# A change to a kernel

A Trainium2 kernel in raw Bass. Each change is traced through the code before it is run; then its result is given, and at the end why.

## The inputs

From the reference program:

~~~python
D_MODEL = 1024
BATCH = 1
SEQ = 1024
DEPTH = 2
N_MIXERS = 3
EPS = 1e-6
NEG_BIG = -1e30
POOL_WINDOWS = (2, 4, 8, 16)
POOL_WIDTH = 2 * D_MODEL
POOL_GROUP = POOL_WIDTH // len(POOL_WINDOWS)
ATT_GROUPS = ((128, 1), (512, 4), (2048, 16))
ATT_HEAD_DIM = 128
ATT_HEADS = D_MODEL // ATT_HEAD_DIM
ATT_WIDTH = ATT_HEADS * ATT_HEAD_DIM
ROPE_DIM = ATT_HEAD_DIM // 4
ROPE_THETA = 500000.0
RET_HEADS = 4
RET_QK_DIM = D_MODEL // RET_HEADS
RET_V_DIM = 2 * D_MODEL // RET_HEADS
RET_QK = RET_HEADS * RET_QK_DIM
RET_V = RET_HEADS * RET_V_DIM
RET_CHUNK = 128
RET_THETA = 10000.0
RET_DECAY_BASE = 5.0
N_POOL_LAYERS = len(range(0, DEPTH, N_MIXERS))
N_ATT_LAYERS = len(range(1, DEPTH, N_MIXERS))
N_RET_LAYERS = len(range(2, DEPTH, N_MIXERS))
kernel_name = "hybrid_pool_dilattn_retention_encoder"
F32 = jnp.float32
_drawn_inputs = setup_inputs
def setup_inputs(seed: int = 0) -> dict:
    key = jax.random.key(seed)
    ks = jax.random.split(key, 20)
    n_g = len(ATT_GROUPS)
    def dense(k, shape, fan_in):
        return jax.random.normal(k, shape, F32) * (fan_in ** -0.5)
    def gain(k, shape):
        return 1.0 + 0.02 * jax.random.normal(k, shape, F32)
    x = jax.random.normal(ks[0], (BATCH, SEQ, D_MODEL), F32)
    pool_norm = gain(ks[1], (N_POOL_LAYERS, D_MODEL))
    pool_w_in = dense(ks[2], (N_POOL_LAYERS, D_MODEL, 2 * POOL_WIDTH), D_MODEL)
    pool_w_group = dense(ks[3], (N_POOL_LAYERS, len(POOL_WINDOWS), POOL_GROUP, POOL_GROUP), POOL_GROUP)
    pool_scale = gain(ks[4], (N_POOL_LAYERS, POOL_WIDTH))
    pool_w_out = dense(ks[5], (N_POOL_LAYERS, POOL_WIDTH, D_MODEL), POOL_WIDTH)
    att_norm = gain(ks[6], (N_ATT_LAYERS, D_MODEL))
    att_w_in = dense(ks[7], (N_ATT_LAYERS, D_MODEL, 3 * n_g * ATT_WIDTH + ATT_WIDTH), D_MODEL)
    att_q_norm = gain(ks[8], (N_ATT_LAYERS, n_g, ATT_HEAD_DIM))
    att_k_norm = gain(ks[9], (N_ATT_LAYERS, n_g, ATT_HEAD_DIM))
    att_w_out = dense(ks[10], (N_ATT_LAYERS, ATT_WIDTH, D_MODEL), ATT_WIDTH)
    ret_norm = gain(ks[11], (N_RET_LAYERS, D_MODEL))
    ret_w_in = dense(ks[12], (N_RET_LAYERS, D_MODEL, 4 * RET_QK + 2 * RET_V), D_MODEL)
    ret_decay = (RET_DECAY_BASE + jnp.arange(RET_HEADS, dtype=F32))[None, None, :] \
        + 0.1 * jax.random.normal(ks[13], (N_RET_LAYERS, 2, RET_HEADS), F32)
    ret_w_out = dense(ks[14], (N_RET_LAYERS, RET_V, D_MODEL), RET_V)
    return {"x": x,
            "pool_norm": pool_norm, "pool_w_in": pool_w_in, "pool_w_group": pool_w_group,
            "pool_scale": pool_scale, "pool_w_out": pool_w_out,
            "att_norm": att_norm, "att_w_in": att_w_in, "att_q_norm": att_q_norm,
            "att_k_norm": att_k_norm, "att_w_out": att_w_out,
            "ret_norm": ret_norm, "ret_w_in": ret_w_in, "ret_decay": ret_decay, "ret_w_out": ret_w_out}
def setup_inputs(seed=0):
    import zlib
    import numpy as np
    out = dict(_drawn_inputs(seed))
    spreads = {}
    factors = {'pool_norm': 3.948,
     'pool_scale': 6.204,
     'att_norm': 8.0,
     'att_q_norm': 8.0,
     'att_k_norm': 8.0}
    for name, (base, spread) in spreads.items():
        noise = np.random.default_rng([zlib.crc32(name.encode()), seed]).standard_normal(out[name].shape)
        drawn = base * np.exp(spread * noise) if base else spread * noise
        out[name] = __import__('jax').numpy.asarray(drawn.astype(out[name].dtype))
    for name, factor in factors.items():
        out[name] = (out[name] * factor).astype(out[name].dtype)
    return out
~~~

## The kernel

This version passes the check below. Parts that the changes do not touch are left out, as marked.

~~~python
from contextlib import ExitStack
import concourse.bass as bass
from concourse import mybir
F32 = mybir.dt.float32
F32R = mybir.dt.float32r
I32 = mybir.dt.int32
ALU = mybir.AluOpType
ACT = mybir.ActivationFunctionType
AX_X = mybir.AxisListType.X
P = 128
EPS = 1e-6
ROPE = 32
SIDE = 64
STRIDE = (1, 4, 8)
WINDOWS = (2, 4, 8, 16)
PAD = 8
def encoder_program(nc, x, pool_norm, pool_w_in, pool_w_group, pool_scale, pool_w_out, att_norm, att_w_in,
                    att_q_norm, att_k_norm, att_w_out, ident_d, mask0_d, mask1_d, mask2_d, cos_d, sin_d,
                    edge_d, out):
    T, D = x.shape[1], x.shape[2]
    TB, KD = T // P, D // P
    PW = pool_w_out.shape[1]
    NG = len(WINDOWS)
    GB = PW // NG // P
    HD = P
    H = D // HD
    NA = len(STRIDE)
    HALF = 4
# ... lines 29 to 31 left out
    NCHUNK = (H // HALF) * NA
    Q, K, V = range(3)
    PARTS = (K, V, Q)
# ... lines 35 to 46 left out
    unit_of = {}
    def add(key, src, k, n):
        unit_of[key] = len(units)
# ... lines 50 to 71 left out
    UNITS0 = len(units)
# ... lines 73 to 83 left out
    NU = len(units)
    R0, R1, RAW = 4, 6, 2
    def slot(u):
        return u % R0 if u < UNITS0 else (u - UNITS0) % R1
    ctx = ExitStack()
    with ctx:
# ... lines 90 to 92 left out
        def sem(name):
            if name not in sems:
                sems[name] = ctx.enter_context(nc.semaphore(name))
            return sems[name]
        hTh = sb("hTh", [P, KD, TPAD], F32R)
        hTl = sb("hTl", [P, KD, TPAD], F32R)
        raw = sb("raw", [P, RAW, 1024], F32)
        ident = sb("ident", [P, P], F32)
        zero = sb("zero", [P, 1], F32)
# ... lines 102 to 107 left out
        with ExitStack() as l0:
            diff = sb("diff", [P, 2, GB, T], F32R, l0)
            diffh, diffl = diff[:, 0], diff[:, 1]
            w0 = sb("w0", [P, R0, 2, 1024], F32R, l0)
# ... lines 112 to 118 left out
        with ExitStack() as l1:
            w1 = sb("w1", [P, R1, 2, 1024], F32R, l1)
# ... lines 121 to 157 left out
        pair = [ctx.enter_context(nc.psum_tensor(f"pair{i}", [P, 1024], F32)) for i in range(4)]
        def bank(i):
            return pair[i // 2][:, 512 * (i % 2):512 * (i % 2) + 512]
        def wview(u, lo):
            src, k, n = units[u]
            t = w0 if u < UNITS0 else w1
# ... lines 164 to 170 stand in the diff
        xt_done, hhi_done, hlo_done, hpad_done = sem("xt_done"), sem("hhi_done"), sem("hlo_done"), sem("hpad_done")
        u_done, g_done, m_done, o_done = sem("u_done"), sem("g_done"), sem("m_done"), sem("o_done")
        u_copied, d_ready, dhi_done, diff_done = sem("u_copied"), sem("d_ready"), sem("dhi_done"), sem("diff_done")
        silu_done, z_ready, zhi_done, z_done, o_added = (sem("silu_done"), sem("z_ready"), sem("zhi_done"),
                                                         sem("z_done"), sem("o_added"))
        x1_out = sem("x1_out")
        acon_in, kpad_set, wcol_set = sem("acon_in"), sem("kpad_set"), sem("wcol_set")
        proj_done, qsq_done = sem("proj_done"), sem("qsq_done")
        qn_done, rope_done, qt_done, qkT_done, v_done = (sem("qn_done"), sem("rope_done"), sem("qt_done"),
                                                         sem("qkT_done"), sem("v_done"))
        s_done, masked, p_done, ptr_done, pt_ready, pv_done, u_evac = (
            sem("s_done"), sem("masked"), sem("p_done"), sem("ptr_done"), sem("pt_ready"), sem("pv_done"),
            sem("u_evac"))
        u_out = [sem("u_out0"), sem("u_out1")]
        stT_done, st_evac, st_out = sem("stT_done"), sem("st_evac"), sem("st_out")
        f_in, f_sub, f_exp, f_ready, f_out = sem("f_in"), sem("f_sub"), sem("f_exp"), sem("f_ready"), sem("f_out")
        uf_in, merged, o_out = [sem("uf_in0"), sem("uf_in1")], sem("merged"), sem("o_out")
        o_in = [sem(f"o_in{i}") for i in range(HALF)]
        yg_done, ysilu_done, y_ready, yhi_done, y_done = (sem("yg_done"), sem("ysilu_done"), sem("y_ready"),
                                                          sem("yhi_done"), sem("y_done"))
        z1_done, out_ready = sem("z1_done"), sem("out_ready")
        x1_in = [sem(f"x1_in{i}") for i in range(3)]
        out_sent = [sem(f"out_sent{i}") for i in range(3)]
        dve_step, table_loaded = sem("dve_step"), sem("table_loaded")
# ... lines 195 to 208 left out
        before = {}
# ... lines 210 to 223 left out
        def unit_released(u):
            key = key_of[u]
            kind, g = key[0], key[1]
            if kind == "U":
                return u_done, GB * g + key[2] + 1
            if kind == "G":
                return g_done, GB * g + key[2] + 1
            if kind == "M":
                return m_done, GB * g + 2 * key[2] + 2
            if kind == "O":
                return o_done, 2 * TB * g + TB * key[2] + TB
            if kind == "Y":
                return yg_done, g + 1
            n, i = (3 * g + PARTS.index(key[2]), key[3]) if kind == "A" else (3 * NCHUNK + g, key[2])
            if i < 3:
                return w_used, 3 * n + i + 1
            return (proj_done, TB * (n + 1)) if kind == "A" else (z1_done, TB * (g + 1))
# ... lines 241 to 258 left out
        def tile_at(t):
            return t // (3 * TB), PARTS[t // TB % 3], t % TB
        FIRST = (0, 1, 3, 4, 5, 6, 7)
        LEAD = 5
# ... lines 263 to 271 left out
        NT = NCHUNK * 3 * TB
        def attended(t):
            t -= 2
            if 0 <= t < NT and tile_at(t)[1] == Q:
                return TB * (t // (3 * TB)) + t % TB
            return None
        def slots(t):
            a, z = attended(t), attended(t - 1)
            for i in range(4):
                s = 4 * a + i if a is not None else None
                if s is not None:
                    first = 4 * TB * (a // TB)
                    yield s, s - 1 if s > first else None, s - 2 if s > first + 1 else None
                elif z is not None and i < 2:
                    yield None, 4 * z + 3 if i == 0 else None, 4 * z + 2 + i
                else:
# ... lines 288 to 294 stand in the diff
        merge_at = {v_steps[i]: m for m, i in enumerate((2, 5, TB, TB + 3, TB + 6, 2 * TB, 2 * TB + 3, 2 * TB + 6))}
# ... lines 296 to 302 left out
        def _(sp):
            def load_stats(half, groups):
                for g in groups:
                    sp.wait_ge(st_out, 16 * 2 * (NA * half + g + 1))
                    for s, t in enumerate((fm, fden)):
# ... lines 308 to 311 left out
                        for h in range(HALF):
                            src = st_d[g, s, HALF * half + h].rearrange("(r t j) -> t r j", r=STRIDE[g], t=TB)
                            dst = t[TB * h:TB * h + TB, g, :].rearrange("p (r j) -> p r j", r=STRIDE[g])
                            sp.dma_start(dst, src).then_inc(f_in, 16)
            def store_factors(half):
                sp.wait_ge(f_ready, half + 1)
# ... lines 318 to 320 left out
                sp.wait_ge(f_out, 16 * NA * (half + 1))
            def load_outputs(m):
                h, hf = m // 2, m % 2
                buf, arrived, _ = merge_buffer(m)
# ... lines 325 to 329 left out
                elif m == H:
                    for i in range(2):
                        sp.wait_ge(u_out[i], 16 * NCHUNK * TB // 2)
                elif m == H + 1:
                    sp.wait_ge(st_out, 16 * 2 * NCHUNK)
                else:
                    sp.wait_ge(merged, m - 1)
                for g in range(NA):
                    r = STRIDE[g]
                    src = u_d[g, h].rearrange("e (r f j) -> e r f j", r=r, f=2)[:, :, hf, :]
                    sp.dma_start(buf[:, g, :].rearrange("p (r j) -> p r j", r=r), src).then_inc(arrived, 16)
            def load_factors(m):
                h, hf = m // 2, m % 2
                buf, arrived, _ = merge_buffer(m)
                sp.dma_start(buf[:, NA:2 * NA, :],
                             f_d[:, h, 512 * hf:512 * hf + 512].unsqueeze(0).to_broadcast([P, NA, 512])).then_inc(arrived, 16)
# ... lines 346 to 348 left out
            def store_merged(m):
                h, hf = m // 2, m % 2
                sp.wait_ge(merged, m + 1)
                sp.dma_start(o_d[h, :, 512 * hf:512 * hf + 512], uf[:, 0, :]).then_inc(o_out, 16)
# ... lines 353 to 355 left out
            for u, (src, k, n) in enumerate(units):
# ... lines 357 to 363 stand in the diff
                    load_stats(0, range(NA))
                    store_factors(0)
                    load_merge(0)
                elif key == ("A", NA, Q, 1):
                    exchange(0)
                elif key == ("A", NA, Q, 3):
                    exchange(1)
                elif key == ("A", NA + 1, V, 3):
                    exchange(2)
                elif key == ("A", NA + 1, Q, 1):
                    exchange(3)
                elif key == ("A", NA + 1, Q, 3):
                    exchange(4)
                elif key == ("A", NA + 2, V, 3):
                    exchange(5)
                elif key == ("A", NA + 2, Q, 1):
                    exchange(6)
                elif key == ("A", NA + 2, Q, 3):
# ... lines 382 to 388 stand in the diff
                    store_factors(1)
                    load_factors(H)
# ... lines 391 to 427 stand in the diff
                nc.tensor.matmul(out, lh, rh, start=first, stop=False)
                nc.tensor.matmul(out, lh, rl, start=False, stop=False)
                return nc.tensor.matmul(out, ll, rh, start=False, stop=last)
            def transpose_x(layer, tb):
                n = layer * TB + tb
# ... lines 433 to 435 left out
                elif layer:
                    pe.wait_ge(*released(before["x"]))
                buf = (bufU, bufS)[tb % 2]
                for kd in range(KD):
                    last = nc.tensor.transpose(pair[3][:, kd * P:kd * P + P], buf[:, kd * P:kd * P + P], ident[:, :])
                last.then_inc(xt_done, 1)
            def features_by_tokens(u, pr, kdn, rh, rl, col=0):
                wh, wl = wview(u, False), wview(u, True)
                for kd in range(kdn):
                    for hf in range(2):
                        last = three(pair[pr][:, 512 * hf:512 * hf + 512], wh[:, kd, col:col + P],
                                     wl[:, kd, col:col + P], rh(kd, hf), rl(kd, hf), kd == 0, kd == kdn - 1)
                return last
# ... lines 449 to 453 left out
            for q in range(4):
                quarter = slice(256 * q, 256 * q + 256)
                for c in range(3):
# ... lines 457 to 463 stand in the diff
                                     hTl[:, kd, quarter], kd == 0, kd == KD - 1)
                    if q == 3:
                        last.then_inc(u_done, 1)
                    elif c < 2:
                        transpose_x(0, 2 * q + 2 + c)
            def output_part(g, po, tb, i):
                u, pr = unit_of[("O", g, po, i)], pair_of[("O", g, po, tb)]
                for hf in range(2):
                    features = slice(512 * hf, 512 * hf + 512)
                    last = three(pair[pr][:, features], zh[:, i, P * tb:P * tb + P], zl[:, i, P * tb:P * tb + P],
                                 wview(u, False)[:, 0, features], wview(u, True)[:, 0, features], i == 0, i == 1)
                return last
            X_AFTER = (3, 4, 5, 7)
            for n, job in enumerate(jobs):
# ... lines 478 to 481 left out
                kind, g = job[0], job[1]
# ... lines 483 to 495 stand in the diff
                else:
# ... lines 497 to 509 stand in the diff
                    output_part(g, po, tb, 1).then_inc(o_done, 1)
                    if (g, po) == (NG - 1, 1) and tb in X_AFTER:
                        transpose_x(1, X_AFTER.index(tb))
            def project(t, i):
                c, part, b = tile_at(t)
                u = unit_of[("A", c, part, i)]
                if i == 0 and t == TB:
                    pe.wait_ge(hpad_done, 2)
                if i == 0 and bank_before(t) >= 0:
                    cc, pp_, bb = tile_at(bank_before(t))
                    if pp_ == V:
                        pe.wait_ge(v_done, TB * cc + bb + 1)
# ... lines 522 to 528 stand in the diff
                                 wview(u, False)[:, k, :], wview(u, True)[:, k, :], kd == 0, kd == KD - 1)
                if i == 3:
                    last.then_inc(proj_done, 1)
                elif b == TB - 1:
                    last.then_inc(w_used, 1)
# ... lines 534 to 540 stand in the diff
                    last = three(bank(hf), wh[:, kd, :], wl[:, kd, :], tok(hTh)(kd, hf), tok(hTl)(kd, hf),
                                 kd == 0, kd == KD - 1)
                if (hf, i) == (1, 3):
                    last.then_inc(yg_done, 1)
            def transpose_qk(t):
                c, part, b = tile_at(t)
                n = qk_number(c, part, b)
# ... lines 548 to 550 left out
                if part == K and b == 1 and c:
                    pe.wait_ge(st_evac, c)
                for h in range(HALF):
                    last = nc.tensor.transpose(bank(2)[:, P * h:P * h + P], qn[:, n % 2, P * h:P * h + P], ident[:, :])
                last.then_inc(qt_done, 1)
            def scores(n):
                c, h, b = block_at(n)
                pe.wait_ge(qkT_done, qk_number(c, Q, b) + 1)
# ... lines 559 to 563 left out
            def transpose_p(n):
# ... lines 565 to 568 left out
                for i in range(key_cols(c % NA, b)[1] // P):
                    last = nc.tensor.transpose(bank(3 + n % 2)[:, P * i:P * i + P], pp[:, n % 2, P * i:P * i + P],
                                               ident[:, :])
                last.then_inc(ptr_done, 1)
            def values(n):
# ... lines 574 to 580 left out
                for i, v in enumerate(vb):
                    last = nc.tensor.matmul(bank(7)[:, P * h:P * h + P], vv[:, v, HD * h:HD * h + HD],
# ... lines 583 to 590 left out
            for t in range(TB // 2, NT + 3):
                for i, (s, tp, pv) in enumerate(slots(t)):
# ... lines 593 to 600 left out
                    if s is not None:
                        scores(s)
                    if tp is not None:
                        transpose_p(tp)
                    if pv is not None:
                        values(pv)
                if attended(t) is None and attended(t - 1) is not None:
                    pe.wait_ge(qkT_done, qk_number(*tile_at(min(t - 2, NT - 1))) + 1)
                    nc.tensor.transpose(bank(2)[0:2 * HALF * TB, 0:P],
                                        stat[:, :, :, :].rearrange("p s h b -> p (s h b)"),
                                        ident[:, :]).then_inc(stT_done, 1)
                if 1 <= t <= NT and tile_at(t - 1)[1] == Q:
# ... lines 613 to 619 stand in the diff
                    pe.wait_ge(u_evac, NCHUNK * TB)
                elif h > 3:
                    pe.wait_ge(ysilu_done, h - 3)
                last = features_by_tokens(u, h % 4, KD, tok(hTh), tok(hTl))
                last.then_inc(yg_done, 1)
            def project_out(n, hh):
                hf, tb = n // TB, n % TB
# ... lines 627 to 633 stand in the diff
                    last.then_inc(z1_done, 1)
                elif tb == TB - 1 and k:
                    last.then_inc(w_used, 1)
# ... lines 637 to 647 left out
        def _(dve):
            steps = [0]
            def link(ins):
                steps[0] += 1
                ins.then_inc(dve_step, 1)
                dve.wait_ge(dve_step, steps[0])
            def root_guess(v, y):
                link(nc.vector.tensor_scalar(y.bitcast(I32), v.bitcast(I32), -0.5, float(0x5F3759DF),
                                             ALU.mult, ALU.add))
            def newton(v, t, y, steps):
                for _ in range(steps):
# ... lines 659 to 664 stand in the diff
                    dve.wait_ge(o_done, n + 1)
                    nc.vector.tensor_tensor(xs[:, tb, :], pair[pair_of[("O", g, po, tb)]][:, :], xs[:, tb, :],
                                            ALU.add).then_inc(o_added, 1)
            def norm_x(layer):
                def lows(tb):
                    n = layer * TB + tb
                    dve.wait_ge(hhi_done, n + 1)
                    nc.vector.tensor_tensor(hTl[:, :, P * tb:P * tb + P],
                                            pair[3][:, :].rearrange("p (k c) -> p k c", k=KD),
                                            hTh[:, :, P * tb:P * tb + P].bitcast(F32), ALU.subtract).then_inc(hlo_done, 1)
                def roots(first, end):
                    dve.wait_ge(sq_done, layer * TB + end)
# ... lines 677 to 680 left out
                def scale(tb):
                    if tb >= 2:
                        dve.wait_ge(xt_done, layer * TB + tb - 1)
# ... lines 684 to 686 left out
                def add(*tbs):
# ... lines 688 to 690 left out
                dve.wait_ge(nw_in, 16 * (layer + 1))
# ... lines 692 to 721 left out
            def pool_block(g, c):
# ... lines 723 to 726 left out
                while k < w:
                    ext = w // 2 - k
                    lo, num = PAD - ext, T + 2 * ext
                    s = max(k // 2, 1)
                    a, b = (-1, 0) if k == 1 else (-s, s)
                    link(nc.vector.tensor_tensor(dst[:, lo:lo + num], src[:, lo + a:lo + a + num],
                                                 src[:, lo + b:lo + b + num], ALU.add))
                    src, dst, k = dst, src, 2 * k
                ends = src[:, PAD:PAD + T].rearrange("p (a b) -> p a b", b=8)[:, 0:TB * 16:TB * 16 - 1, :]
                link(nc.vector.tensor_tensor(ends, ends, edge[:, g, :, :], ALU.mult))
# ... lines 737 to 742 stand in the diff
                if w >= 8:
                    link(nc.vector.memset(bufU[:, 0:PAD], 0.0))
                    link(nc.vector.memset(bufU[:, PAD + T:], 0.0))
            def z_block(g, c):
                n = GB * g + c
                dve.wait_ge(silu_done, n + 1)
                dve.wait_ge(m_done, n + 1)
# ... lines 750 to 755 stand in the diff
            dve.wait_ge(xt_done, TB)
            link(nc.vector.memset(bufU[:, 0:PAD], 0.0))
            link(nc.vector.memset(bufU[:, PAD + T:], 0.0))
            for g in range(NG):
# ... lines 760 to 772 stand in the diff
            dve.wait_ge(xn_done, 2 * TB)
# ... lines 774 to 776 left out
            def fold(g, part):
                i = NA * (part == K) + g
                hr = ROPE // 2
                w = wrow[:, i, :].unsqueeze(1)
                nc.vector.tensor_tensor(cosw[:, :, :], cosb[:, g, :, :], w.to_broadcast([P, TB, ROPE]), ALU.mult)
                nc.vector.tensor_tensor(sinw[:, :, 0:hr], sinb[:, g, :, 0:hr],
                                        w[:, :, hr:].to_broadcast([P, TB, hr]), ALU.mult)
                link(nc.vector.tensor_tensor(sinw[:, :, hr:], sinb[:, g, :, hr:],
                                             w[:, :, 0:hr].to_broadcast([P, TB, hr]), ALU.mult))
# ... lines 786 to 834 left out
            def factors(half):
# ... lines 836 to 848 left out
                for g in range(NA):
                    last = nc.vector.tensor_tensor(natural(fden[:, g, :], g), grouped(fm, g), natural(ftot, g),
                                                   ALU.mult)
                last.then_inc(f_ready, 1)
            def merge(m):
# ... lines 854 to 865 left out
                link(nc.vector.tensor_tensor(buf[:, NA, :], buf[:, NA, :], buf[:, NA + 1, :], ALU.add))
                nc.vector.tensor_tensor(out, buf[:, NA, :], buf[:, NA + 2, :], ALU.add).then_inc(merged, 1)
            for t in range(NT + 3):
                c, part, b = tile_at(t - 1) if 1 <= t <= NT else (0, V, 1)
                stages = []
                if part != V:
                    if b == 0:
                        fold(c % NA, part)
                    stages = [mean_square, inverse_root, norm_and_rotate]
                for i, (s, tp, pv) in enumerate(slots(t)):
                    if s is not None:
                        row_max(s)
                    if tp is not None:
# ... lines 879 to 889 stand in the diff
                dve.wait_ge(u_out[i], 16 * NCHUNK * TB // 2)
            for h in range(H):
# ... lines 892 to 904 left out
                for hf in range(2):
                    tok_half = slice(512 * hf, 512 * hf + 512)
# ... lines 907 to 912 stand in the diff
                s = n % 3
                nc.vector.tensor_tensor(uf[:, s, :], bank(n % 4), uf[:, s, :], ALU.add).then_inc(out_ready, 1)
        @block.scalar
        def _(act):
            act.dma_start(xs[:, 0, :], x2[0:P, :]).then_inc(xin[0], 16)
            act.dma_start(bufG[:, :], pool_norm[0:1, :].to_broadcast([P, D])).then_inc(nw_in, 16)
# ... lines 919 to 923 left out
            act.dma_start(edge[:, :, :, :].rearrange("p g a b -> p (g a b)"),
                          edge_d.to_broadcast([P, NG * 16])).then_inc(const_in, 16)
            def load_tables():
# ... lines 927 to 930 left out
                for k, w in enumerate((att_q_norm, att_k_norm)):
                    act.dma_start(wr[:, k], w[0:1, :, 0:ROPE].to_broadcast([P, NA, ROPE])).then_inc(acon_in, 16)
                    act.dma_start(wc[:, k], w[0, :, ROPE:HD].rearrange("g e -> e g"),
                                  allow_slow_non_contiguous=True).then_inc(acon_in, 16)
# ... lines 935 to 940 stand in the diff
                    act.wait_ge(xt_done, n + 1)
                    nc.scalar.activation(hTh[:, :, P * tb:P * tb + P],
                                         pair[3][:, :].rearrange("p (k c) -> p k c", k=KD),
                                         ACT.Copy).then_inc(hhi_done, 1)
                def square(tb):
                    n = layer * TB + tb
                    if layer == 0:
# ... lines 948 to 950 left out
                    else:
                        act.wait_ge(o_added, 2 * TB * NG - TB + tb + 1)
                        act.dma_start(x1_d[P * tb:P * tb + P, :], xs[:, tb, :]).then_inc(x1_out, 16)
                        if tb == 6:
                            act.wait_ge(o_added, 2 * TB * NG)
                            load_tables()
                    if n:
# ... lines 958 to 972 stand in the diff
                for tb in range(4, TB):
                    highs(tb)
                if layer == 1:
                    act.wait_ge(hhi_done, TB + 1)
                    nc.scalar.activation(hTh[:, :, T:TPAD], hTh[:, :, 0:SIDE].bitcast(F32),
                                         ACT.Copy).then_inc(hpad_done, 1)
            act.wait_ge(zero_set, 1)
            nc.scalar.activation(squares[:, 0:1], zero[:, :], ACT.Square).then_inc(table_loaded, 1)
            act.wait_ge(table_loaded, 1)
            norm_x(0)
            for g in range(NG):
                for c in range(GB):
                    n = GB * g + c
# ... lines 986 to 988 left out
                    else:
# ... lines 990 to 1000 stand in the diff
                    if n == 0:
                        act.wait_ge(xn_done, TB)
# ... lines 1003 to 1012 stand in the diff
            act.wait_ge(x1_out, 16 * TB)
# ... lines 1014 to 1016 left out
            def square(t):
                n = qk_number(*tile_at(t))
# ... lines 1019 to 1022 left out
            def take_qk(t):
                c, part, b = tile_at(t)
# ... lines 1025 to 1037 left out
            def take_v(t):
                c, part, b = tile_at(t)
# ... lines 1040 to 1049 left out
            def take_u(a):
# ... lines 1051 to 1054 left out
                nc.scalar.activation(uo[:, a % 2, :, :], bank(7).rearrange("p (h t) -> p h t", h=HALF),
                                     ACT.Copy).then_inc(u_evac, 1)
# ... lines 1057 to 1060 left out
            def take_stat(c):
# ... lines 1062 to 1064 left out
                nc.scalar.activation(statT[:, :], bank(2)[0:2 * HALF * TB, 0:P], ACT.Copy).then_inc(st_evac, 1)
# ... lines 1066 to 1073 left out
            for t in range(NT + 3):
                if 2 <= t <= NT + 1 and tile_at(t - 2)[1] == Q:
                    take_qk(t - 2)
                part = tile_at(t - 1)[1] if 1 <= t <= NT else None
                if part == V:
# ... lines 1079 to 1104 stand in the diff
            act.wait_ge(o_out, 16 * H)
            for h in range(HALF):
# ... lines 1107 to 1114 left out
            for h in range(H):
# ... lines 1116 to 1119 left out
                        load_x1(n)
                nc.scalar.activation(gate[:, h, :], pair[h % 4][:, :], ACT.Silu).then_inc(ysilu_done, 1)
# ... lines 1122 to 1127 stand in the diff
                if n >= 1:
                    act.wait_ge(out_ready, n)
                    act.dma_start(tile(out2, n - 1), uf[:, (n - 1) % 3, :]).then_inc(out_sent[(n - 1) % 3], 16)
            for i in range(3):
                act.wait_ge(out_sent[i], 16 * len(range(i, 2 * TB, 3)))
_INS = ["x", "pool_norm", "pool_w_in", "pool_w_group", "pool_scale", "pool_w_out", "att_norm", "att_w_in",
        "att_q_norm", "att_k_norm", "att_w_out"]
# ... lines 1135 to 1175 left out
~~~

## The check

Each version is built for the chip and then run in the instruction-level simulator with its race detector on. The run must end, and the outputs must be finite and agree with the reference within bounds. A version can fail by a data race, a semaphore race, a deadlock, NaN or inf, wrong values, a read of memory that it has not written, or a refusal by the build. The simulator fills memory that was never written with NaN and refuses most reads of bytes that still belong to an earlier tile. The race detector takes semaphore waits and drains, with what follows from them, as order. Queue order serves between TensorE's matmuls and transposes, except in the row-tile case below; on another engine it does not order a compute instruction's write after an earlier compute instruction's read, whatever the distance. It also counts as data races, when nothing orders them, two engines on one PSUM bank and 32-partition quadrant, reads included; two matmuls from different row tiles of one tiling mode into one bank and quadrant; and two Pool instructions in which different Q7 cores both read or both write the same 16 partitions, the cores being counted from each operand's start partition. A wait on an engine's compute instruction covers its earlier compute instructions. Most reads of SBUF or PSUM bytes last written under another tensor's name are refused, padding included.

## Change 1, to the kernel above

~~~diff
--- before.py
+++ after.py
@@ -164,7 +164,7 @@
             return t[:, slot(u), 1 if lo else 0, :].rearrange("p (k c) -> p k c", k=k)
         xin = [sem(f"xin{i}") for i in range(TB)]
         raw_in = [sem(f"raw_in{i}") for i in range(RAW)]
-        w_hi, w_hi_act, w_lo, w_used = sem("w_hi"), sem("w_hi_act"), sem("w_lo"), sem("w_used")
+        w_hi, w_lo, w_lo_pool, w_used = sem("w_hi"), sem("w_lo"), sem("w_lo_pool"), sem("w_used")
         const_in, ident_in, zero_set = sem("const_in"), sem("ident_in"), sem("zero_set")
         nw_in = sem("nw_in")
         sq_done, xn_done = sem("sq_done"), sem("xn_done")
@@ -288,7 +288,24 @@
                     yield None, None, None
         def block_at(n):
             return n // (HALF * TB), n % HALF, n // HALF % TB
-        act_units = [unit_of[("A", c, part, 3)] for c in range(NCHUNK) for part in PARTS if c or part == Q]
+        POOL_UNITS = [*range(4), *range(UNITS0, UNITS0 + 4)]
+        def lo_ready(u):
+            if u in POOL_UNITS:
+                return w_lo_pool, POOL_UNITS.index(u) + 1
+            return w_lo, u + 1 - sum(v < u for v in POOL_UNITS)
+        def hi_view(u):
+            return (w0 if u < UNITS0 else w1)[:, slot(u), 0, :]
+        def lo_view(u):
+            return (w0 if u < UNITS0 else w1)[:, slot(u), 1, :]
+        def after(key):
+            return unit_of[key] + R0
+        def next_part(t):
+            return (t // TB + 1) * 4 + UNITS0
+        def early_split(t):
+            steps = (3, 4) if t < TB else (3, 5)
+            return next_part(t) + steps.index(t % TB) if t < NT and t % TB in steps else None
+        def late_split(t):
+            return t == LEAD if t < TB else t < NT and t % TB == TB - 1
         block = ctx.enter_context(nc.Block())
         v_steps = [t + 1 for t in range(NT // 2, NT) if tile_at(t)[1] == V]
         factor_step = v_steps[0]
@@ -357,7 +374,7 @@
                 if u == 0:
                     sp.wait_ge(xin[0], 16)
                 if u >= RAW:
-                    sp.wait_ge(w_lo, u - RAW + 1)
+                    sp.wait_ge(*lo_ready(u - RAW))
                 sp.dma_start(raw[:, u % RAW, :].rearrange("p (k c) -> p k c", k=k), src).then_inc(raw_in[u % RAW], 16)
                 key = key_of[u]
                 if key == ("A", NA, V, 3):
@@ -382,7 +399,7 @@
                     store_merged(H - 1)
                     sp.wait_ge(o_out, 16 * H)
                     load_stats(1, (0, 1))
-                elif key == ("Y", 5):
+                elif key == ("Y", 7):
                     load_stats(1, (2,))
                     load_outputs(H)
                     load_outputs(H + 1)
@@ -391,37 +408,20 @@
                     load_factors(H + 1)
                     load_merge(H + 2)
                     load_merge(H + 3)
-                elif key == ("Y", 6):
+                elif key == ("Z", 0, 0):
                     load_merge(H + 4)
                     load_merge(H + 5)
-                elif key == ("Y", 7):
+                elif key == ("Z", 0, 1):
                     load_merge(H + 6)
                     load_merge(H + 7)
         @block.gpsimd
         def _(pool):
             nc.gpsimd.memset(zero[:, :], 0.0).then_inc(zero_set, 1)
             pool.wait_ge(zero_set, 1)
-            for u in range(NU):
-                pool.wait_ge(raw_in[u % RAW], 16 * (u // RAW + 1))
-                if u < UNITS0:
-                    if u >= R0:
-                        pool.wait_ge(*unit_released(u - R0))
-                elif u < UNITS0 + R1:
-                    if u < UNITS0 + 4:
-                        pool.wait_ge(m_done, GB * NG)
-                    else:
-                        pool.wait_ge(*unit_released(UNITS0 - 1))
-                else:
-                    pool.wait_ge(*unit_released(u - R1))
-                w = w0 if u < UNITS0 else w1
-                hi, lo = w[:, slot(u), 0, :], w[:, slot(u), 1, :]
-                r = raw[:, u % RAW, :]
-                if u in act_units:
-                    pool.wait_ge(w_hi_act, act_units.index(u) + 1)
-                else:
-                    nc.gpsimd.tensor_tensor(hi, r, zero[:, 0:1].to_broadcast([P, 1024]), ALU.add).then_inc(w_hi, 1)
-                    pool.wait_ge(w_hi, u + 1 - sum(a < u for a in act_units))
-                nc.gpsimd.tensor_tensor(lo, r, hi.bitcast(F32), ALU.subtract).then_inc(w_lo, 1)
+            for u in POOL_UNITS:
+                pool.wait_ge(w_hi, u + 1)
+                nc.gpsimd.tensor_tensor(lo_view(u), raw[:, u % RAW, :], hi_view(u).bitcast(F32),
+                                        ALU.subtract).then_inc(w_lo_pool, 1)
         @block.tensor
         def _(pe):
             def three(out, lh, ll, rh, rl, first, last):
@@ -457,7 +457,7 @@
                     if c == 0:
                         pe.wait_ge(hlo_done, 2 * q + 2)
                     if q == 0:
-                        pe.wait_ge(w_lo, c + 1)
+                        pe.wait_ge(*lo_ready(c))
                     wh, wl = wview(unit_of[("U", 0, c)], False), wview(unit_of[("U", 0, c)], True)
                     for kd in range(KD):
                         last = three(pair[c][:, quarter], wh[:, kd, :], wl[:, kd, :], hTh[:, kd, quarter],
@@ -483,13 +483,13 @@
                 pr = pair_of[job]
                 if kind in "UG":
                     u = unit_of[job]
-                    pe.wait_ge(w_lo, u + 1)
+                    pe.wait_ge(*lo_ready(u))
                     last = features_by_tokens(u, pr, KD, tok(hTh), tok(hTl))
                     last.then_inc(u_done if kind == "U" else g_done, 1)
                 elif kind == "M":
                     c = job[2]
                     u = unit_of[("M", g, c // 2)]
-                    pe.wait_ge(w_lo, u + 1)
+                    pe.wait_ge(*lo_ready(u))
                     pe.wait_ge(diff_done, GB * (g + 1))
                     last = features_by_tokens(u, pr, GB, tok(diffh), tok(diffl), P * (c % 2))
                     last.then_inc(m_done, 1)
@@ -497,13 +497,13 @@
                     po, tb = job[2], job[3]
                     lead = 3 if (g, po) == (NG - 1, 1) else 1
                     if tb == 0:
-                        pe.wait_ge(w_lo, unit_of[("O", g, po, 0)] + 1)
+                        pe.wait_ge(*lo_ready(unit_of[("O", g, po, 0)]))
                         pe.wait_ge(z_done, GB * g + 2 * po + 1)
                         for ahead in range(lead):
                             if ahead:
                                 pe.wait_ge(*released(before[("O", g, po, ahead)]))
                             output_part(g, po, ahead, 0)
-                        pe.wait_ge(w_lo, unit_of[("O", g, po, 1)] + 1)
+                        pe.wait_ge(*lo_ready(unit_of[("O", g, po, 1)]))
                         pe.wait_ge(z_done, GB * g + 2 * po + 2)
                     if tb >= lead:
                         output_part(g, po, tb, 0)
@@ -522,7 +522,7 @@
                     else:
                         pe.wait_ge(qn_done, qk_number(cc, pp_, bb) + 1)
                 if b == 0:
-                    pe.wait_ge(w_lo, u + 1)
+                    pe.wait_ge(*lo_ready(u))
                 for k in range(2):
                     kd = 2 * i + k
                     last = three(tile_bank(t), tokens(hTh, kd, c % NA, b, part), tokens(hTl, kd, c % NA, b, part),
@@ -534,7 +534,7 @@
             def first_gate(t, i):
                 hf, u = t - NT, unit_of[("Y", 0)]
                 if i == 0:
-                    pe.wait_ge(w_lo, u + 1)
+                    pe.wait_ge(*lo_ready(u))
                     pe.wait_ge(qn_done, qk_number(*tile_at(bank_before(t))) + 1)
                 wh, wl = wview(u, False), wview(u, True)
                 for kd in (2 * i, 2 * i + 1):
@@ -613,7 +613,7 @@
                     transpose_qk(t - 1)
             for h in range(1, H):
                 u = unit_of[("Y", h)]
-                pe.wait_ge(w_lo, u + 1)
+                pe.wait_ge(*lo_ready(u))
                 if h == 1:
                     pe.wait_ge(st_evac, NCHUNK)
                 elif h == 3:
@@ -627,7 +627,7 @@
                 i, k = hh // 2, hh % 2
                 u = unit_of[("Z", hf, i)]
                 if tb == 0 and k == 0:
-                    pe.wait_ge(w_lo, u + 1)
+                    pe.wait_ge(*lo_ready(u))
                 last = three(bank(n % 4), yh[:, hh, P * tb:P * tb + P], yl[:, hh, P * tb:P * tb + P],
                              wview(u, False)[:, k, :], wview(u, True)[:, k, :], hh == 0, hh == H - 1)
                 if hh == H - 1:
@@ -659,6 +659,10 @@
                     link(nc.vector.scalar_tensor_tensor(out=t, in0=y, scalar=-0.5, in1=y, op0=ALU.mult, op1=ALU.mult))
                     link(nc.vector.tensor_tensor(t, t, v, ALU.mult))
                     link(nc.vector.scalar_tensor_tensor(out=y, in0=t, scalar=1.5, in1=y, op0=ALU.add, op1=ALU.mult))
+            def split_lo(u):
+                dve.wait_ge(w_hi, u + 1)
+                nc.vector.tensor_tensor(lo_view(u), raw[:, u % RAW, :], hi_view(u).bitcast(F32),
+                                        ALU.subtract).then_inc(w_lo, 1)
             def add_out(g, po, tbs=range(TB)):
                 for tb in tbs:
                     n = 2 * TB * g + TB * po + tb
@@ -737,6 +741,7 @@
                 mid = src[:, PAD:PAD + T]
                 nc.vector.scalar_tensor_tensor(out=mid, in0=mid, scalar=1.0 / w, in1=pair[pair_of[("U", g, c)]][:, :],
                                                op0=ALU.mult, op1=ALU.subtract).then_inc(d_ready, 1)
+                split_lo(after(("U", g, c)))
                 dve.wait_ge(dhi_done, n + 1)
                 nc.vector.tensor_tensor(diffl[:, c, :], mid, diffh[:, c, :].bitcast(F32),
                                         ALU.subtract).then_inc(diff_done, 1)
@@ -750,6 +755,8 @@
                 nc.vector.scalar_tensor_tensor(out=bufG[:, :], in0=pair[pair_of[("M", g, c)]][:, :],
                                                scalar=pscale[:, n:n + 1], in1=bufG[:, :], op0=ALU.mult,
                                                op1=ALU.mult).then_inc(z_ready, 1)
+                if c == 0:
+                    split_lo(after(("G", g, 0)))
                 dve.wait_ge(zhi_done, n + 1)
                 nc.vector.tensor_tensor(zl[:, c % 2, :], bufG[:, :], zh[:, c % 2, :].bitcast(F32),
                                         ALU.subtract).then_inc(z_done, 1)
@@ -760,13 +767,24 @@
                 pool_block(g, 0)
                 if g:
                     add_out(g - 1, 1)
+                    split_lo(after(("O", g - 1, 1, 0)))
+                    split_lo(after(("O", g - 1, 1, 1)))
                 for c in range(1, GB):
                     pool_block(g, c)
                 z_block(g, 0)
                 z_block(g, 1)
-                add_out(g, 0)
+                split_lo(after(("M", g, 0)))
+                split_lo(after(("G", g, 1)))
+                add_out(g, 0, range(1))
+                split_lo(after(("G", g, 2)))
+                add_out(g, 0, range(1, TB))
+                split_lo(after(("O", g, 0, 0)))
+                split_lo(after(("O", g, 0, 1)))
                 z_block(g, 2)
                 z_block(g, 3)
+                if g < NG - 1:
+                    split_lo(after(("M", g, 1)))
+                    split_lo(after(("G", g, 3)))
             norm_x(1)
             dve.wait_ge(x1_out, 16 * TB)
             dve.wait_ge(acon_in, 16 * 9)
@@ -879,11 +897,19 @@
                         take_pt(tp)
                     if i < len(stages):
                         stages[i](t - 1)
+                    if late_split(t) and i in (2, 3):
+                        split_lo(next_part(t) + i)
+                if early_split(t) is not None:
+                    split_lo(early_split(t))
+                if t in (NT, NT + 1):
+                    split_lo(unit_of[("Y", 4 + t - NT)])
                 if t == factor_step:
                     factors(0)
                 if t in merge_at:
                     merge(merge_at[t])
             factors(1)
+            split_lo(unit_of[("Y", 6)])
+            split_lo(unit_of[("Y", 7)])
             dve.wait_ge(pv_done, NCHUNK * TB * HALF)
             dve.wait_ge(st_out, 16 * 2 * NCHUNK)
             for i in range(2):
@@ -907,6 +933,10 @@
                     dve.wait_ge(yhi_done, 2 * h + hf + 1)
                     nc.vector.tensor_tensor(yl[:, h, tok_half], yo[:, hf, :], yh[:, h, tok_half].bitcast(F32),
                                             ALU.subtract).then_inc(y_done, 1)
+                if h < 6:
+                    split_lo(unit_of[("Z", h // 4, h % 4)])
+            split_lo(unit_of[("Z", 1, 2)])
+            split_lo(unit_of[("Z", 1, 3)])
             for n in range(2 * TB):
                 dve.wait_ge(x1_in[n % 3], 16 * (n // 3 + 1))
                 dve.wait_ge(z1_done, n + 1)
@@ -935,6 +965,13 @@
                 act.dma_start(mask0[:, :, :], mask0_d.rearrange("m p c -> p m c")).then_inc(acon_in, 16)
                 act.dma_start(mask1[:, :, :], mask1_d.rearrange("m p c -> p m c")).then_inc(acon_in, 16)
                 act.dma_start(mask2[:, :], mask2_d).then_inc(acon_in, 16)
+            def split_hi(u):
+                act.wait_ge(raw_in[u % RAW], 16 * (u // RAW + 1))
+                if UNITS0 <= u < UNITS0 + R1:
+                    act.wait_ge(m_done, GB * NG)
+                elif u >= R0:
+                    act.wait_ge(*unit_released(u - (R0 if u < UNITS0 else R1)))
+                nc.scalar.activation(hi_view(u), raw[:, u % RAW, :], ACT.Copy).then_inc(w_hi, 1)
             def norm_x(layer):
                 def highs(tb):
                     n = layer * TB + tb
@@ -958,15 +995,20 @@
                         act.wait_ge(sq_done, n)
                     nc.scalar.activation(squares[:, :], xs[:, tb, :], ACT.Square,
                                          accum_out=ss[:, tb:tb + 1]).then_inc(sq_done, 1)
+                u = UNITS0 if layer else 0
                 square(0)
                 square(1)
+                split_hi(u)
                 highs(0)
+                split_hi(u + 1)
                 square(2)
                 square(3)
                 highs(1)
+                split_hi(u + 2)
                 square(4)
                 square(5)
                 highs(2)
+                split_hi(u + 3)
                 highs(3)
                 square(6)
                 square(7)
@@ -990,11 +1032,15 @@
                         act.wait_ge(diff_done, n)
                     nc.scalar.activation(bufU[:, PAD:PAD + T], pair[pair_of[("U", g, c)]][:, :],
                                          ACT.Copy).then_inc(u_copied, 1)
+                    split_hi(after(("U", g, c)))
                     act.wait_ge(d_ready, n + 1)
                     if g:
                         act.wait_ge(m_done, GB * g)
                     fin = bufU if g % 2 else bufS
                     nc.scalar.activation(diffh[:, c, :], fin[:, PAD:PAD + T], ACT.Copy).then_inc(dhi_done, 1)
+                    if g and c == 0:
+                        split_hi(after(("O", g - 1, 1, 0)))
+                        split_hi(after(("O", g - 1, 1, 1)))
                 for c in range(GB):
                     n = GB * g + c
                     act.wait_ge(g_done, n + 1)
@@ -1003,10 +1049,22 @@
                     else:
                         act.wait_ge(z_done, n)
                     nc.scalar.activation(bufG[:, :], pair[pair_of[("G", g, c)]][:, :], ACT.Silu).then_inc(silu_done, 1)
+                    if c == 0:
+                        split_hi(after(("G", g, 0)))
+                    elif c == 2:
+                        split_hi(after(("G", g, 2)))
+                        split_hi(after(("O", g, 0, 0)))
+                        split_hi(after(("O", g, 0, 1)))
                     act.wait_ge(z_ready, n + 1)
                     if n >= 2:
                         act.wait_ge(o_done, 2 * TB * ((n - 2) // GB) + TB * ((n - 2) % GB // 2) + TB)
                     nc.scalar.activation(zh[:, c % 2, :], bufG[:, :], ACT.Copy).then_inc(zhi_done, 1)
+                    if c == 1:
+                        split_hi(after(("M", g, 0)))
+                        split_hi(after(("G", g, 1)))
+                    elif c == 3 and g < NG - 1:
+                        split_hi(after(("M", g, 1)))
+                        split_hi(after(("G", g, 3)))
             act.wait_ge(z_done, GB * NG)
             act.dma_start(bufG[:, :], att_norm[0:1, :].to_broadcast([P, D])).then_inc(nw_in, 16)
             norm_x(1)
@@ -1079,26 +1137,34 @@
                     take_v(t - 1)
                 elif part is not None:
                     square(t - 1)
+                last = late_split(t)
+                if last and part != Q:
+                    split_hi(next_part(t) + 2)
+                if t == LEAD:
+                    split_hi(next_part(t) + 3)
                 if 2 <= t <= NT + 1 and tile_at(t - 2)[1] == K:
                     take_qk(t - 2)
+                if last and part != Q and t > LEAD:
+                    split_hi(next_part(t) + 3)
                 z = attended(t - 1)
                 for i, (s, tp, pv) in enumerate(slots(t)):
                     if i == 2 and z is not None:
                         take_u(z)
                     if s is not None:
                         exps(s)
+                    if last and part == Q and i in (0, 1):
+                        split_hi(next_part(t) + 2 + i)
                 if attended(t) is None and z is not None:
                     take_stat(z // TB)
                 if t == factor_step:
                     exp_factors(0)
-                if t + 1 < NT and (t + 1) % TB == 0:
-                    c, part, _ = tile_at(t + 1)
-                    u = unit_of[("A", c, part, 3)]
-                    if u in act_units:
-                        act.wait_ge(raw_in[u % RAW], 16 * (u // RAW + 1))
-                        act.wait_ge(*unit_released(u - R1))
-                        nc.scalar.activation(w1[:, slot(u), 0, :], raw[:, u % RAW, :], ACT.Copy).then_inc(w_hi_act, 1)
+                if early_split(t) is not None:
+                    split_hi(early_split(t))
+                if t in (NT, NT + 1):
+                    split_hi(unit_of[("Y", 4 + t - NT)])
             exp_factors(1)
+            split_hi(unit_of[("Y", 6)])
+            split_hi(unit_of[("Y", 7)])
             act.wait_ge(u_out[0], 16 * NCHUNK * TB // 2)
             act.wait_ge(u_out[1], 16 * NCHUNK * TB // 2)
             act.wait_ge(st_out, 16 * 2 * NCHUNK)
@@ -1122,6 +1188,10 @@
                 for hf in range(2):
                     act.wait_ge(y_ready, 2 * h + hf + 1)
                     nc.scalar.activation(yh[:, h, 512 * hf:512 * hf + 512], yo[:, hf, :], ACT.Copy).then_inc(yhi_done, 1)
+                if h < 6:
+                    split_hi(unit_of[("Z", h // 4, h % 4)])
+            split_hi(unit_of[("Z", 1, 2)])
+            split_hi(unit_of[("Z", 1, 3)])
             for n in range(2 * TB + 1):
                 if 2 <= n < 2 * TB:
                     load_x1(n)
~~~

### Trace

1. Hunks in order.
   - `w_hi_act` goes; `w_lo_pool` comes.
   - `act_units` gives way to `POOL_UNITS`, `lo_ready`, `hi_view`, `lo_view`, `after`, `next_part`, `early_split`, `late_split`.
   - SP: the `raw` reuse wait becomes `lo_ready(u - RAW)`; the late merge loads move from keys Y5, Y6, Y7 to Y7, Z(0,0), Z(0,1).
   - Pool: the loop over all units shrinks to units 0-3 and UNITS0..UNITS0+3, low parts only.
   - PE: every `w_lo` wait becomes `lo_ready`.
   - DVE: `split_lo` calls are spread through pool blocks, z blocks, the attention loop, the Y loop and before the output loop.
   - ACT: `split_hi` calls are placed alike, and the slot waits (`unit_released`) now sit there.
   - No allocation, shape or bank changes.

2. Unit numbering. The split calls imply a layer 0 order of U0..U3 = 0..3, G0 4, M0 5, G1 6, G2 7, O00 8, O01 9, M1 10, G3 11, U(1,0) 12, O10 13, O11 14, U(1,1) 15. That is 14 per group, 56 in all. The lines that build `units` are left out, but `after` = +4 walks 4, 5, 6, ... without a gap on both ACT and DVE. The last call pair, `after(("O", 3, 0, 0))` and `after(("O", 3, 0, 1))`, gives 54 and 55. Layer 1: A has 6 × 3 × 4 = 72 units, 56..127; Y has 128..135; Z has 136..143.

3. Counting. `w_hi` rises only on ACT, once per unit in order, so `w_hi >= u + 1` means unit u. `w_lo` skips the Pool's units: lo_ready(4) = 5 - 4 = 1 and lo_ready(60) = 61 - 8 = 53, and DVE makes 52 splits in layer 0. These agree. One engine increments each semaphore, so there is no mixing.

4. Is the low part ordered after the slot's old reader? ACT waits on `unit_released`, then writes hi and increments `w_hi`; DVE or Pool waits on `w_hi` before writing lo. The release carries over. `raw` is safe too: its next load waits for the low split, which itself followed the ACT read.

5. Units 60 and 61 formerly waited for `unit_released(UNITS0 - 1)`; now only `act.wait_ge(m_done, GB * NG)`. Slots 4 and 5 of `w1` start at 32 KiB, where `diff` (2·4·1024·4 B = 32 KiB) ends and `w0` begins. Is PE still reading `w0`? ACT reaches these splits at t = 3 and 4, after layer 1's `square(7)`, which waits for `o_added` 64 - 8 + 7 + 1 = 64. DVE's adds wait for each `o_done`. All reads of `w0` are finished, so the weaker wait is enough.

6. Operands. An ACT Copy from SBUF to SBUF is legal. The DVE subtract has two SBUF inputs starting at partition 0, so the Trainium skill's rule on VectorE inputs in different quadrants (VectorE page) does not bite.

7. Layer 0 cycles, since ACT and DVE now wait inside their streams. Unit 4: ACT writes hi after `u_copied`; DVE writes lo after `d_ready`, before waiting on `dhi_done`. ACT does not need lo(4) until raw 6. It goes forward. Mid group: ACT at c = 2 splits unit 11 after the silu, then unit 12, which needs `o_done` 8. DVE does `add_out(g, 0, range(1))`, lo(11), then the other adds, which free PE. This goes forward provided the job list runs G2 before the O jobs that need those adds; that list is left out. At c = 0 of the next group `diffh` precedes the O splits, so DVE can reach `add_out(g - 1, 1)`.

8. Attention loop. t = 3 and 4 split 60 and 61, t = 5 splits 62 and 63 (late, slots i = 2, 3 on DVE). A middle part splits at t % 8 = 3, 5 and 7, four units each. The last part, t = 136..143, gives next_part = 18·4 + 56 = 128, so Y0..Y3; t = 144 and 145 give Y4 and Y5. Numbers stay in order.

9. Y6 and Y7 need slots of units 128 and 129: `yg_done` 1 and 2. PE gets there from Y0 and Y1, whose splits are done. Z(0,0)..Z(1,1), units 136..141, need slots of Y2..Y7, `yg_done` 3..8. The calls sit after h = 0..5. PE's Y7 waits for `ysilu_done` 4, and ACT has 6 silus by the end of h = 5. On the slot waits nothing sticks. The placement of SP's merge loads against the `split` of Z(0,0) depends on DVE's second-half merge lines, which are left out.

10. Z(1,2), unit 142, slot (142 - 56) % 6 = 2. ACT: `split_hi(unit_of[("Z", 1, 2)])` calls `act.wait_ge(*unit_released(u - (R0 if u < UNITS0 else R1)))` with 136 = Z(0,0). For Z, n = 3·6 + 0 = 18 and i = 0, so the wait is `w_used >= 55`. Can 55 arrive? The projections supply 18 parts × 3 = 54. The 55th is in `project_out`: `elif tb == TB - 1 and k: last.then_inc(w_used, 1)`, which is n = 7, hh = 1.

11. What must happen before n = 7? It writes `bank(n % 4)` = bank 3, which n = 3 filled before; n = 4, 5, 6 likewise reuse banks 0, 1, 2. Those sums are emptied only by `nc.vector.tensor_tensor(uf[:, s, :], bank(n % 4), uf[:, s, :], ALU.add).then_inc(out_ready, 1)`. PE's loop and its wait are left out, yet a passing program must hold the overwrite until that DVE read. So PE stops at n = 4 until DVE has done n = 0.

12. Where is DVE? It runs `split_lo(unit_of[("Z", 1, 2)])` before `for n in range(2 * TB)`. That split begins `dve.wait_ge(w_hi, u + 1)` = 143. ACT gives 143 only after `w_used` 55. PE gives 55 only after n = 7. PE passes n = 4 only after the DVE output loop starts. DVE starts it only after 143. The cycle closes: DVE, ACT, PE, DVE.

13. Is there an escape? `w_used` has no other increment in the printed code, and neither engine can skip its wait, being in order. Before the change the Pool made this split in a stream of its own, so DVE could empty banks 0-3 while the Pool waited for Z(0,0)'s slot. Having only 8 Z units and 6 slots makes Z(1,2) the first Z that depends on another Z. Z(1,3) waits likewise for `w_used` 56.

14. Weighing. Counts, slot aliasing and transitive orders close. The output-projection tail does not: with four accumulator banks, DVE must empty n = 0..3 before Z(0,0)'s slot is free, but DVE stands in front of that work waiting for the slot's next weights. This holds on every schedule, needs no timing, and comes before any output could be compared. The forecast is a deadlock.

Verdict before the run: it deadlocks (chance of passing: 3 in 100).

### Result

The version deadlocked.

~~~text
DeadlockException: Deadlock detected!
simulate(): machine quiescent with 43 timeline(s) still parked — deadlock:
  core 0 I-10332: parked on SemWait { wait: SyncWait { sync_type: semaphore, id: 179, ant_name: Some("out_ready"), wait_mode: sem_ge_imm, wait_value: Some(1), wait_reg: None }, receive_overhead_ns: 29 }
  core 0 I-1034
~~~

## Trying a fix

Steps 10 to 12 found it. `out_ready` at 1 is DVE's first output add, which never comes; the parked waiter is likely PE at n = 4. The message is cut, so its other 42 timelines are unseen. Z(1,3) needs `w_used` 56 and moves too.

~~~diff
--- before.py
+++ after.py
@@ -936,7 +936,8 @@
                 if h < 6:
                     split_lo(unit_of[("Z", h // 4, h % 4)])
-            split_lo(unit_of[("Z", 1, 2)])
-            split_lo(unit_of[("Z", 1, 3)])
             for n in range(2 * TB):
+                if n == TB:
+                    split_lo(unit_of[("Z", 1, 2)])
+                    split_lo(unit_of[("Z", 1, 3)])
                 dve.wait_ge(x1_in[n % 3], 16 * (n // 3 + 1))
                 dve.wait_ge(z1_done, n + 1)
@@ -1191,7 +1192,8 @@
                 if h < 6:
                     split_hi(unit_of[("Z", h // 4, h % 4)])
-            split_hi(unit_of[("Z", 1, 2)])
-            split_hi(unit_of[("Z", 1, 3)])
             for n in range(2 * TB + 1):
+                if n == TB:
+                    split_hi(unit_of[("Z", 1, 2)])
+                    split_hi(unit_of[("Z", 1, 3)])
                 if 2 <= n < 2 * TB:
                     load_x1(n)
~~~

DVE now empties n = 0 to 7 before it waits for `w_hi` 143, and ACT issues `load_x1(7)` before it waits for `w_used` 55. PE can therefore finish n = 7 and release both slots; only n = 8 onward needs units 142 and 143. Split order and counts stay the same. The left-out PE loop could interleave the halves, and a race or wrong value that the deadlock hid may still show, so some doubt remains. Chance of passing: 86 in 100.

The patched version passed the check.

The run confirms that splitting units 142 and 143 at n == TB on both engines ends the deadlock, with no race or wrong value behind it; it was not run on a chip. The patch cures the fault and keeps the change. DVE now takes these low parts only after its add of n = 7. The parked waiter and PE's loop order were guesses at left-out lines.

## Why change 1 failed

The deciding rule comes from the code: each engine meets its waits in program order, so no wait may stand in front of work on which its own signal depends. Before the change the Pool met the slot wait in a stream of its own, and DVE's adds stayed free. A chip would hang too (not run): the Trainium skill's page on debugging hangs lists unsatisfiable semaphore waits as a cause.

The trace in hindsight. The forecast was right, and steps 10 to 12 decided it. Two numbers hold on a recount: 56 + 72 + 8 = 136 for Z(0,0), and 142 - 6 = 136. Steps 7 and 9 left the job list and the second-half merge lines open; the patched version keeps those placements and passes, which settles them in the simulator. Step 11 inferred PE's bank wait, whose line is left out, and the parked `out_ready` wait fits that inference without proving it.

To carry over. When weight preparation moves from an engine of its own into the queue that also empties the accumulator banks, follow each slot-release wait to the matmul that meets it and check that no work needed by that matmul, such as a bank emptying, stands behind the wait or behind another engine's wait that depends on it, as DVE's wait on `w_hi` does here.
